# A change to a kernel

A Trainium2 kernel in Tile. Each change is traced through the code before it is run; then its result is given, and at the end why.

## The inputs

From the reference program:

~~~python
D_MODEL = 1024
BATCH = 1
SEQ = 512
DEPTH = 1
N_META = 16
POOL_WIDTH = D_MODEL // 2
POOL_WINDOWS = (2, 4, 8, 16)
POOL_GROUP = POOL_WIDTH // len(POOL_WINDOWS)
N_HEADS = 8
HEAD_DIM = 64
ATTN_WIDTH = N_HEADS * HEAD_DIM
Q_BLOCK = 128
RMS_EPS = 1e-6
IN_SIZES = (POOL_WIDTH, POOL_WIDTH, ATTN_WIDTH, ATTN_WIDTH, ATTN_WIDTH, ATTN_WIDTH, N_HEADS, D_MODEL, D_MODEL)
N_IN = 2 * POOL_WIDTH + 4 * ATTN_WIDTH + N_HEADS + 2 * D_MODEL
CHUNK = 64
TOKEN_BLOCK = 128
EPS = 1e-6
SB_HEADS = 8
SB_HEAD_DIM = 64
SB_WIDTH = SB_HEADS * SB_HEAD_DIM
MLA_HEADS = 8
MLA_NOPE_DIM = 64
MLA_ROPE_DIM = 32
MLA_QK_DIM = MLA_NOPE_DIM + MLA_ROPE_DIM
MLA_V_DIM = 64
MLA_Q_RANK = 384
MLA_KV_RANK = 256
MLA_WIDTH = MLA_HEADS * MLA_V_DIM
ROPE_THETA = 10000.0
MIX_WIDTH = SB_WIDTH + MLA_WIDTH
IN_SPLITS = (SB_WIDTH, 2 * SB_WIDTH, 3 * SB_WIDTH,
             3 * SB_WIDTH + MLA_Q_RANK,
             3 * SB_WIDTH + MLA_Q_RANK + MLA_KV_RANK)
PEER_HEADS = 8
PEER_N_KEYS = 128
def setup_inputs(seed=0):
    out = dict(first_inputs(seed))
    for name, value in second_inputs(seed + 1).items():
        if name != "x":
            out[name + "_2"] = value
    return out
def setup_inputs(seed=0):
    import zlib
    import numpy as np
    out = dict(_drawn_inputs(seed))
    spreads = {}
    factors = {'norm_g': 5.179,
     'attn_norm_2': 2.85,
     'cq_norm_2': 5.763,
     'ckv_norm_2': 3.749,
     'q_norm_2': 5.486,
     'k_norm_2': 6.265,
     'sb_out_norm_2': 5.436,
     'mla_out_norm_2': 5.411,
     'ffn_norm_2': 8.0,
     'peer_w_q_2': 5.318,
     'peer_sub_keys_2': 5.292,
     'peer_u_2': 5.856,
     'peer_v_2': 5.298}
    for name, (base, spread) in spreads.items():
        noise = np.random.default_rng([zlib.crc32(name.encode()), seed]).standard_normal(out[name].shape)
        drawn = base * np.exp(spread * noise) if base else spread * noise
        out[name] = __import__('jax').numpy.asarray(drawn.astype(out[name].dtype))
    for name, factor in factors.items():
        out[name] = (out[name] * factor).astype(out[name].dtype)
    return out
~~~

## The kernel

This version passes the check below. Parts that the changes do not touch are left out, as marked.

~~~python
import math
from contextlib import ExitStack
import numpy as np
import concourse.bass as bass
import concourse.tile as tile
from concourse import mybir
from concourse._compat import with_exitstack
F32 = mybir.dt.float32
F32R = mybir.dt.float32r
BF16 = mybir.dt.bfloat16
I32 = mybir.dt.int32
F16 = mybir.dt.float16
U32 = mybir.dt.uint32
AF = mybir.ActivationFunctionType
OP = mybir.AluOpType
# ... lines 16 to 25 left out
EPS = 1e-6
# ... lines 27 to 38 left out
def run_all(*gens):
    gens = [g for g in gens if g is not None]
    while gens:
        for g in list(gens):
            try:
                next(g)
# ... lines 45 to 50 left out
def hybrid_mla_peer_kernel(ctx: ExitStack, tc: tile.TileContext, x, meta, gains, rows, bforget, wf, w1v, w1u, poolw,
                           wup, wout, pos, w2v, w2u, wcq, wckv, wuq, wukv, wo, wpq, skT, uT, peer_u, peer_v, out, stop=None):
    nc = tc.nc
    V, S, G, PE = nc.vector, nc.scalar, nc.gpsimd, nc.tensor
# ... lines 55 to 58 left out
    strm = strm_stack.enter_context(tc.tile_pool(name="strm", bufs=2, side="right"))
    small = ctx.enter_context(tc.tile_pool(name="small", bufs=4))
    ps = ctx.enter_context(tc.tile_pool(name="ps", bufs=1, space=PSUM))
    ctx.enter_context(tc.manual_schedule())
    def bank(tag, bufs):
        return ps.tile([128, 512], F32, name=tag, tag=tag, bufs=bufs)
# ... lines 65 to 83 left out
    G.affine_select(ident, ident, pattern=[[1, 128]], compare_op=OP.is_equal, fill=0.0, base=0, channel_multiplier=-1)
# ... lines 85 to 94 left out
    lo_eng = {"e": V}
# ... lines 96 to 99 left out
            r = strm.tile([128, 2048], F32, name="wraw", tag="wraw")
# ... lines 101 to 103 left out
    def split_next():
        i = st["split"]
        if i < len(stream):
# ... lines 107 to 110 left out
            lo_eng["e"].tensor_tensor(lo[:, :n], r[:, :n], hi[:, :n].bitcast(F32), op=OP.subtract)
# ... lines 112 to 122 left out
    def ahead():
        if st["split"] <= st["use"]:
            split_next()
            load_next()
# ... lines 127 to 132 left out
        V.tensor_tensor(lo, src, hi.bitcast(F32), op=OP.subtract)
    def row_of(dst, name, eng=None):
        o, w = ROWS[name]
        (eng or nc.scalar).dma_start(dst, rows[:, o:o + w].to_broadcast([dst.shape[0], w]))
    def rstd_from_ss(ss, n, p=128, cols=1):
        t = small.tile([128, 8], F32, name="rs_t", tag="rs_t")
        r = small.tile([128, 8], F32, name="rs_r", tag="rs_r")
        V.tensor_scalar(t[:p, :cols], ss, 1.0 / n, EPS, op0=OP.mult, op1=OP.add)
# ... lines 141 to 143 left out
    def col_of(pool, src, n, p=128):
        ss = small.tile([128, 1], F32, name="ss", tag="ss")
        S.activation(junkb[:p, :n], src, AF.Square, accum_out=ss[:p])
        return rstd_from_ss(ss[:p], n, p)
# ... lines 148 to 151 left out
    def t_tile(u, m, rhs, nk, n=512, o=None):
        o = mm_bank() if o is None else o
        for k in range(nk):
            mm3(o[:, :n], sel_of(u, k, slice(m * 128, (m + 1) * 128)), rhs(k), k == 0, k == nk - 1)
        return o
    def mm_group(o, lhs, u, nk, k0=0, total=None):
        total = nk if total is None else total
        for k in range(nk):
            mm3(o, lhs(k0 + k), (u[0][:, k, :], u[1][:, k, :]), k0 + k == 0, k0 + k == total - 1)
    def tr_tile(src, cols, name="mm", bufs=2):
# ... lines 162 to 165 left out
    def tail(out_tile, a, b, c, tr, ev, after):
        out_tile(0); ahead(); a(0)
# ... lines 168 to 174 left out
    def weave(main, fill, every):
        i = 0
        live = True
        for _ in main:
            i += 1
            if live and int(i / every) > int((i - 1) / every):
                try:
                    next(fill)
# ... lines 183 to 186 left out
    def tok_proj(lhs, add, last):
        for n in range(2):
            acc = [bank("s", 2), bank("pt", 2), bank("s", 2), bank("pt", 2)]
            for kc in range(2):
# ... lines 191 to 196 left out
                for tt in range(TT):
                    one(tt)
                    if tt == 0:
                        ahead()
# ... lines 201 to 204 left out
    with ExitStack() as c1:
# ... lines 206 to 221 left out
        for tt in range(2, TT):
# ... lines 223 to 257 left out
        def v_tile(tt, kc):
# ... lines 259 to 261 left out
            if kc == 1:
                S.copy(vt[:, tt, :], bk[tt])
# ... lines 264 to 281 left out
        G.affine_select(bmask, bmask, pattern=[[-16, 4]], compare_op=OP.is_ge, fill=0.0, base=0, channel_multiplier=1)
        G.affine_select(bmask, bmask, pattern=[[16, 4]], compare_op=OP.is_ge, fill=0.0, base=15, channel_multiplier=-1)
# ... lines 284 to 291 left out
        G.affine_select(sel, sel, pattern=[[1, 8], [0, 128]], compare_op=OP.is_equal, fill=0.0, base=0, channel_multiplier=-1)
        S.activation(wf2[0], wf_t, AF.Copy)
        V.tensor_tensor(wf2[1], wf_t, wf2[0].bitcast(F32), op=OP.subtract)
# ... lines 295 to 297 left out
        V.tensor_tensor(eye2.rearrange("p (r m) -> p r m", r=4), ident[:32, 0:16].unsqueeze(1).to_broadcast([32, 4, 16]),
                        ident[:32, 16:32].unsqueeze(1).to_broadcast([32, 4, 16]), op=OP.add)
        v_tile(3, 1)
        o = mm_bank()
        for k in range(KD):
            for w in range(2):
                PE.matmul(o[:32, :], hL[:, k, :], uv[k // 4][w][:, k % 4, :], start=(k == 0 and w == 0), stop=(k == KD - 1 and w == 1))
            if k == 3:
                ahead()
# ... lines 307 to 310 left out
        def meta_v():
            o = mm_bank()
            PE.matmul(o[:64, :], eye2, vm, start=True, stop=True)
            V.tensor_tensor(vblk.rearrange("p u (h d) -> p u h d", h=4), o[:64, :].rearrange("p (u h d) -> p u h d", u=2, h=4),
                            bmask.unsqueeze(1).unsqueeze(3).to_broadcast([64, 2, 4, 64]), op=OP.mult)
# ... lines 316 to 329 left out
        for kc in range(2):
            u = unit(4, 512)
            for tt in range(TT):
                mm_group(acc[tt][:, :], lambda k: sel_of(hT, k, tok(tt)), u, 4, 4 * kc, 8)
                if tt == 0:
                    ahead()
                    if kc == 0:
                        meta_v()
                if kc == 1:
                    th = t1([128, 512], "th", bufs=2)
                    S.activation(th, acc[tt], AF.Tanh, scale=0.5)
# ... lines 341 to 355 left out
        S.activation(fa, fa, AF.Exp, scale=-1.0)
        S.activation(fa, fa, AF.Ln, bias=1.0)
        V.tensor_scalar(fz, fz, -1.0, 0.0, op0=OP.mult, op1=OP.max)
        V.tensor_tensor_scan(C, fz, fa, 0.0, op0=OP.add, op1=OP.add)
        qT = qk[:, :4 * T].rearrange("p (m t) -> p m t", m=4)
        kT = qk[:, 4 * T:].rearrange("p (m t) -> p m t", m=4)
        for uu in range(2):
            u = unit(8, 256)
            for m in range(2):
                o = t_tile(u, m, hx, 8)
                if m == 0:
                    ahead()
                S.activation(qT[:, 2 * uu + m, :], o, AF.Copy, scale=0.125)
        cb = tA([128, 8, 528], "cb", tag="cb")
        for h in range(H):
            b = bank("s" if h % 2 else "pt", 2)
            PE.matmul(b, sel[:, h, :], C[:, 16:528], start=True, stop=True)
            (S.copy if h % 2 else V.tensor_copy)(cb[:, h, 0:512], b)
# ... lines 374 to 377 left out
        for uu in range(2):
            u = unit(8, 256)
            meta_a("k", u)
            for m in range(2):
                o = t_tile(u, m, hx, 8)
                if m == 0:
                    ahead()
# ... lines 385 to 387 left out
        def half_tile(u, m, rhs, o, part, nk=8):
            for k in range(part * nk // 2, (part + 1) * nk // 2):
                mm3(o, sel_of(u, k, slice(m * 128, (m + 1) * 128)), rhs(k), k == 0, k == nk - 1)
        def fill1():
            for uu in range(2):
                u = unit(8, 256)
                meta_a("u", u)
                for m in range(2):
# ... lines 396 to 399 left out
                    if m == 0:
                        ahead()
# ... lines 402 to 406 left out
            for g in range(4):
# ... lines 408 to 426 left out
                if g % 2 == 0:
                    ahead()
                zp = t1([128, 512], "th", bufs=2)
                S.activation(zp, o, AF.Tanh, scale=0.5)
# ... lines 431 to 435 left out
            for uu in range(4):
                u = unit(8, 256)
                for m in range(2):
# ... lines 439 to 442 left out
                    if m == 0:
                        ahead()
                    S.activation(tg[:, 2 * uu + m, :], o, AF.Tanh, scale=0.5)
# ... lines 446 to 459 left out
        V.tensor_reduce(mnm, mt, axis=AX.X, op=OP.min)
        def att_a(qt, g):
            n = 128 * (qt + 1)
            sc = tB([128, 4, 528], "sc", tag="sc")
            sm = small.tile([128, 4], F32, name="sum1", tag="sum1")
            scs[qt, g], sums[qt, g] = sc, sm
            mn2 = small.tile([128, 4], F32, name="mn2", tag="mn2")
            G.tensor_copy(sc[:, :, 512:528], mt[:, qt, 4 * g:4 * g + 4, :])
            for hh in range(4):
# ... lines 469 to 475 left out
                S.activation(sc[:, hh, 512 - n:528], sc[:, hh, 512 - n:528], AF.Exp, scale=-1.0,
                             bias=mn2[:, hh:hh + 1], accum_out=sm[:, hh:hh + 1])
                yield
        def att_b(qt, g):
# ... lines 480 to 487 left out
            rs = small.tile([128, 4], F32, name="rs1", tag="rs1")
# ... lines 489 to 491 left out
            for hh in range(4):
# ... lines 493 to 496 left out
                (S.copy if hh % 2 else V.tensor_copy)(pts[:, :n], pt[:, :n])
# ... lines 498 to 505 left out
            V.tensor_tensor(zs, zs, rs.unsqueeze(2).to_broadcast([128, 4, 64]), op=OP.mult)
            V.tensor_tensor(zz[:, qt, g * 256:(g + 1) * 256], zz[:, qt, g * 256:(g + 1) * 256], av[:, :256], op=OP.mult)
            yield
        def attention1():
            steps = [(qt, g) for qt in range(4) for g in range(2)]
            prev = None
            for s in steps + [None]:
# ... lines 513 to 515 left out
                while done < 2:
                    done = 0
                    for gg in (ga, gb):
                        try:
                            next(gg)
# ... lines 521 to 531 left out
        for uu in range(4):
            u = unit(8, 256)
            for m in range(2):
                o = t_tile(u, m, hx, 8)
                if m == 0:
                    ahead()
                S.activation(ga_t[:, 2 * uu + m, :], o, AF.Tanh, scale=0.5)
# ... lines 539 to 549 left out
        for uu in range(4):
# ... lines 551 to 553 left out
            for m in range(2):
# ... lines 555 to 557 left out
                if m == 0:
                    ahead()
# ... lines 560 to 564 left out
                S.activation(mg[0][:, d, :], m1, AF.Copy, scale=0.5)
                V.scalar_tensor_tensor(mg[1][:, d, :], m1, 0.5, mg[0][:, d, :].bitcast(F32), op0=OP.mult, op1=OP.subtract)
        for tt in range(TT):
# ... lines 568 to 572 left out
        ssq = {tt: small.tile([128, 2, 2], F32, name="ssq", tag="ssq") for tt in range(TT)}
        def add_half(tt, n, a):
            d = xres[:, tt, n * 512:(n + 1) * 512]
            V.tensor_tensor(d, d, a, op=OP.add)
            S.activation(junkb[:, :512], d, AF.Square, accum_out=ssq[tt][:, n, 0:1])
            V.tensor_tensor(d, d, frow[:, n * 512:(n + 1) * 512], op=OP.mult)
            S.activation(junkb[:, :512], d, AF.Square, accum_out=ssq[tt][:, n, 1:2])
        uv2 = []
        def last1(one, acc):
            bks = {}
            def b_(tt):
                s2 = small.tile([128, 2], F32, name="s2", tag="s2")
                p2_ = small.tile([128, 2], F32, name="pp", tag="pp")
                V.tensor_tensor(s2, ssq[tt][:, 0, :], ssq[tt][:, 1, :], op=OP.add)
                V.tensor_scalar(p2_[:, 0:1], s2[:, 0:1], 1.0 / D, EPS, op0=OP.mult, op1=OP.add)
                V.tensor_scalar(s2[:, 0:1], p2_[:, 0:1], EPS, None, op0=OP.mult)
# ... lines 589 to 597 left out
                bks[tt] = [tr_tile(xs[:, tt, :], range(4 * kk, 4 * kk + 4), *names[kk]) for kk in range(2)]
            def ev_(tt):
                for kk in range(2):
                    sl = (slice(None), slice(4 * kk, 4 * kk + 4), tok(tt))
                    split_evac(h2[0][sl], h2[1][sl], bks[tt][kk].rearrange("p (k t) -> p k t", k=4))
            vacc = []
            def after(tt):
                if tt == 0:
                    uv2.append(unit(4, 512))
                vacc.append(bank("s" if tt % 2 else "pt", 2))
                mm_group(vacc[tt][:, :], lambda k: sel_of(h2, k, tok(tt)), uv2[0], 4, 0, 8)
                if tt == 1:
                    ahead()
                if tt < 3:
                    return
                u = unit(4, 512)
                for t in range(TT):
                    mm_group(vacc[t][:, :], lambda k: sel_of(h2, k, tok(t)), u, 4, 4, 8)
                    if t == 0:
                        ahead()
                    S.copy(sv[:, t, :], vacc[t])
            tail(one, lambda tt: add_half(tt, 1, acc[tt]), b_, c_, tr_, ev_, after)
        for _ in tok_proj(lambda k, sl: sel_of(mg, k, sl), lambda tt, a: add_half(tt, 0, a), last1):
            pass
        for tt in range(TT):
            S.activation(xres[:, tt, :], xres[:, tt, :], AF.Copy, scale=rr[:, tt, 0:1])
    if stop == 1:
        for tt in range(TT):
            nc.sync.dma_start(out[tok(tt), :], xres[:, tt, :])
        return
    with ExitStack() as c2:
        p2 = c2.enter_context(tc.tile_pool(name="p2", bufs=1))
        def t2(shape, name, dt=F32, tag=None, bufs=None):
            return p2.tile(shape, dt, name=name, tag=tag or name, bufs=bufs)
        hx = lambda k: (h2[0][:, k, :], h2[1][:, k, :])
        sq = tB([128, 4, T], "sq", tag="sc")
        sk = tB([128, 4, T], "sk", tag="sc")
        def sqk(dst, scl):
            for uu in range(2):
                u = unit(8, 256)
                for m in range(2):
                    o = t_tile(u, m, hx, 8)
                    if m == 0:
                        ahead()
                    S.activation(dst[:, 2 * uu + m, :], o, AF.Copy, scale=scl)
        posi = t2([128, TT], "posi", I32)
        nc.scalar.dma_start(posi, pos)
        mrow = t2([128, 192], "mrow")
        row_of(mrow, "qk")
        crow = t2([128, 640], "crow")
        row_of(crow, "ckv")
        posf = t2([128, TT], "posf")
        V.tensor_copy(posf, posi)
        invf = t2([128, 16], "invf")
        for j in range(16):
            G.memset(invf[:, j:j + 1], INV_FREQ[j])
        sqk(sq, 0.125)
        ang = t2([128, TT, 16], "ang")
        V.tensor_tensor(ang, posf.unsqueeze(2).to_broadcast([128, TT, 16]),
                        invf.unsqueeze(1).to_broadcast([128, TT, 16]), op=OP.mult)
        cs = t2([128, 2, TT, 16], "cs")
        rn = t2([128, TT, 16], "rn")
        C1, C2 = 6.28125, 0.0019350051879882812
        C3 = 2.0 * math.pi - C1 - C2
        MAGIC = 12582912.0
        for w in range(2):
            d = cs[:, w]
            V.tensor_scalar(rn, ang, 1.0 / (2.0 * math.pi), 0.25 if w == 0 else 0.0, op0=OP.mult, op1=OP.add)
            V.tensor_scalar(rn, rn, MAGIC, MAGIC, op0=OP.add, op1=OP.subtract)
            V.scalar_tensor_tensor(d, rn, -C1, ang, op0=OP.mult, op1=OP.add)
            V.scalar_tensor_tensor(d, rn, -C2, d, op0=OP.mult, op1=OP.add)
            V.scalar_tensor_tensor(d, rn, -C3, d, op0=OP.mult, op1=OP.add)
            if w == 0:
                V.tensor_scalar(d, d, math.pi / 2.0, None, op0=OP.add)
            V.tensor_scalar(d, d, 3.1415925, -3.1415925, op0=OP.min, op1=OP.max)
            S.activation(d, d, AF.Sin)
        V.tensor_scalar(mrow[:, 0:96], mrow[:, 0:96], 96.0 ** -0.5, None, op0=OP.mult)
        S.preload_act_table_set("natural_log_exp_and_others")
        sqk(sk, 1.0)
        so_ = tA([128, 2, TT, T], "so", tag="cb")
# ... lines 678 to 685 stand in the diff
        def rope_ops(dst, src, tt, heads):
            c = cs[:, 0, tt, :].unsqueeze(1).to_broadcast([128, heads, 16])
            s = cs[:, 1, tt, :].unsqueeze(1).to_broadcast([128, heads, 16])
            ra = t2([128, 8, 16], "ra", bufs=2)[:, :heads]
            rb = t2([128, 8, 16], "rb", bufs=2)[:, :heads]
            a, b = src[:, :, 0:16], src[:, :, 16:32]
            G.tensor_tensor(ra, a, c, op=OP.mult)
            G.tensor_tensor(rb, b, s, op=OP.mult)
            ra2 = t2([128, 8, 16], "ra", bufs=2)[:, :heads]
            rb2 = t2([128, 8, 16], "rb", bufs=2)[:, :heads]
            G.tensor_tensor(ra2, a, s, op=OP.mult)
# ... lines 697 to 707 stand in the diff
            def cq_tile(us, tt):
                o = mm_bank()
                mm_group(o[:, :384], lat(tt), us[0], 4, 0, 8)
                yield
                mm_group(o[:, :384], lat(tt), us[1], 4, 4, 8)
                r = col_of(p2, o[:, :384], 384)
                cn["q", tt] = t2([128, 384], "cqn", bufs=2)
                V.scalar_tensor_tensor(cn["q", tt], o[:, :384], r, crow[:, 0:384], op0=OP.mult, op1=OP.mult)
                yield
            def ck_tile(us, tt):
                o = mm_bank()
                mm_group(o[:, :288], lat(tt), us[0], 4, 0, 8)
                yield
                mm_group(o[:, :288], lat(tt), us[1], 4, 4, 8)
                S.activation(junkb[:, :32], o[:, 256:288], AF.Square, accum_out=sspe[:, tt:tt + 1])
                r = col_of(p2, o[:, :256], 256)
                kgt = t2([128, 32], "kgt", bufs=2)
                V.tensor_tensor(kgt, o[:, 256:288], mrow[:, 96 + 64:192], op=OP.mult)
                cn["k", tt] = t2([128, 256], "ckn", bufs=2)
                V.scalar_tensor_tensor(cn["k", tt], o[:, :256], r, crow[:, 384:640], op0=OP.mult, op1=OP.mult)
                rope_ops(krot[:, tt, :].unsqueeze(1), kgt.unsqueeze(1), tt, 1)
                yield
            def c_T(which, dst, tt):
                src = cn.pop((which, tt))
                nk = src.shape[1] // 128
                b = tr_tile(src, range(nk))
                split_evac(dst[:, 0, :, tok(tt)], dst[:, 1, :, tok(tt)], b[:, :nk * 128].rearrange("p (k t) -> p k t", k=nk))
                yield
            def uq_half(us, tt, n):
                if n == 0:
                    cn["qn", tt] = t2([128, 8, 96], "qn", bufs=3)
# ... lines 739 to 756 stand in the diff
            def uk_half(u, tt, n):
                if n == 0:
                    cn["kn", tt] = t2([128, 8, 96], "qn", bufs=3)
                kn = cn["kn", tt]
                o = mm_bank()
                for k in range(2):
# ... lines 763 to 776 stand in the diff
                ss8 = small.tile([128, 8], F32, name="ss8", tag="ss8")
# ... lines 778 to 783 stand in the diff
                yield
            def heads_T(which, tt, hg):
                if which not in mqk:
                    mqk[which] = tA([96, 8, T], "m" + which, tag="qk" if which == "qn" else "vz")
                src, dst = cn[which, tt], mqk[which]
                b = mm_bank()
                for hh in range(4):
                    PE.transpose(b[:96, tok(hh)], src[:, 4 * hg + hh, :], ident)
                bv = b[:96, :].rearrange("p (h t) -> p h t", h=4)
                (S.copy if hg else V.tensor_copy)(dst[:, 4 * hg:4 * hg + 4, tok(tt)], bv)
                yield
            us = [unit(4, 384), unit(4, 384)]
            yield from cq_tile(us, 0)
            yield from cq_tile(us, 1)
            yield from c_T("q", cq2, 0)
            yield from cq_tile(us, 2)
            yield from c_T("q", cq2, 1)
            yield from cq_tile(us, 3)
            us = [unit(4, 288), unit(4, 288)]
            yield from c_T("q", cq2, 2)
            yield from ck_tile(us, 0)
            yield from c_T("q", cq2, 3)
            yield from ck_tile(us, 1)
            yield from c_T("k", ck2, 0)
            yield from ck_tile(us, 2)
            yield from c_T("k", ck2, 1)
            yield from ck_tile(us, 3)
            us = [unit(3, 384), unit(3, 384)]
            yield from uq_half(us, 0, 0)
            yield from c_T("k", ck2, 2)
            yield from uq_half(us, 0, 1)
            yield from c_T("k", ck2, 3)
            for tt in range(1, TT):
# ... lines 817 to 852 stand in the diff
            return bank("mi", 1) if i % 3 == 2 else bank("s", 2)
        def z_bank4(i):
            return (mm_bank if i % 2 else lambda: bank("s", 2))()
        def a_T(i, f, qt, heads, pts):
            n = 128 * (qt + 1)
            pt = bank("pt", 2)
            for gi in range(len(heads)):
                for j in range(qt + 1):
                    c = gi * n + j * 128
                    PE.transpose(pt[:, c:c + 128], f[:, c:c + 128], ident)
            w = len(heads) * n
            pts[i] = t2([128, 512], "pts", bufs=2)
            (S.copy if i % 2 else V.tensor_copy)(pts[i][:, :w], pt[:, :w])
        def a_V(i, qt, heads, pts, src, avs):
            n = 128 * (qt + 1)
            if qt not in avs:
                avs[qt] = bank("av", 1)
            for gi, h in enumerate(heads):
                for j in range(qt + 1):
                    c = gi * n + j * 128
                    PE.matmul(avs[qt][:, h * 64:(h + 1) * 64], pts[i][:, c:c + 128], src[:, j, h * 64:(h + 1) * 64],
                              start=(j == 0), stop=(j == qt))
            pts.pop(i)
        def sb_attention():
            steps = [(0, (0, 2, 4, 6)), (0, (1, 3, 5, 7)), (1, (0, 2)), (1, (4, 6)), (1, (1, 3)), (1, (5, 7))]
            steps += [(qt, (h,)) for qt in (2, 3) for h in range(H)]
            n_ = len(steps)
            zs, es, ms, fs, pts, avs = {}, {}, {}, {}, {}, {}
            def scores(i):
                qt, heads = steps[i]
                n = 128 * (qt + 1)
                z = zs[i] = z_bank(i)
                for gi, h in enumerate(heads):
                    pr = slice(64 * (h % 2), 64 * (h % 2) + 64)
                    PE.matmul(z[:, gi * n:(gi + 1) * n], sq[pr, h // 2, tok(qt)], sk[pr, h // 2, 0:n], start=True, stop=False)
                    PE.matmul(z[:, (gi + 1) * n - 128:(gi + 1) * n], identb, mask_s, start=False, stop=True)
            def left(i):
                return len(steps[i][1]) * 128 * (steps[i][0] + 1)
            scores(0)
            for i in range(n_ + 3):
                if i + 1 < n_:
                    scores(i + 1)
                if i < n_:
                    w = left(i)
                    es[i] = t2([128, 512], "sbe", bufs=2)
                    ms[i] = t2([128, 512], "sbm", bufs=2)
                    S.activation(es[i][:, :w], zs[i][:, :w], AF.Abs)
                    V.tensor_scalar(ms[i][:, :w], zs[i][:, :w], 0.0, None, op0=OP.max)
                    S.activation(es[i][:, :w], es[i][:, :w], AF.Exp, scale=-1.0)
                yield
                if 0 <= i - 1 < n_:
                    p = i - 1
                    qt, heads = steps[p]
                    n, w = 128 * (qt + 1), left(p)
                    f = fs[p] = t2([128, 512], "sbf", bufs=3)
                    for gi in range(len(heads)):
                        rv_ = slice((gi + 1) * n - 1, gi * n - 1 if gi else None, -1)
                        V.tensor_tensor_scan(f[:, rv_], ms[p][:, rv_], es[p][:, rv_], 0.0, op0=OP.add, op1=OP.add)
                    V.tensor_tensor(f[:, :w], zs[p][:, :w], f[:, :w], op=OP.subtract)
                    zs.pop(p), es.pop(p), ms.pop(p)
                if i < n_:
                    S.activation(es[i][:, :w_of(i)], es[i][:, :w_of(i)], AF.Ln, bias=1.0)
                if 0 <= i - 2 < n_:
                    a_T(i - 2, fs.pop(i - 2), *steps[i - 2], pts)
                yield
                if 0 <= i - 1 < n_:
                    w = left(i - 1)
                    S.activation(fs[i - 1][:, :w], fs[i - 1][:, :w], AF.Exp)
                if 0 <= i - 3 < n_:
                    qt, heads = steps[i - 3]
                    a_V(i - 3, qt, heads, pts, sv, avs)
                    if i - 3 == n_ - 1 or steps[i - 2][0] != qt:
                        V.tensor_copy(sso[:, qt, :], avs.pop(qt))
                yield
# ... lines 927 to 933 stand in the diff
        row_of(mix, "mix")
        row_of(frow2, "ffn")
        mxs = (tB([128, 4, T], "mxs_hi", F32R, tag="sc"), tB([128, 4, T], "mxs_lo", F32R, tag="sc"))
        mxm = (tB([128, 4, T], "mxm_hi", F32R, tag="ut"), t2([128, 4, T], "mxm_lo", F32R, tag="cq"))
        todo = []
        keep = {}
        def o_norm(src, key, half, dst, tt):
            def n0():
                keep[key] = col_of(p2, src, T)
            def n1():
                V.scalar_tensor_tensor(src, src, keep.pop(key), mix[:, half * 512:(half + 1) * 512], op0=OP.mult, op1=OP.mult)
            def n2():
                b = tr_tile(src, range(4), "mi", 1)
                split_evac(dst[0][:, :, tok(tt)], dst[1][:, :, tok(tt)], b.rearrange("p (k t) -> p k t", k=4))
            return [n0, n1, n2]
        def ml_attention():
            steps = [(0, (0, 1, 2, 3)), (0, (4, 5, 6, 7)), (1, (0, 1)), (1, (2, 3)), (1, (4, 5)), (1, (6, 7))]
            steps += [(qt, (h,)) for qt in (2, 3) for h in range(H)]
            n_ = len(steps)
            zs, fs, pts, avs, sm = {}, {}, {}, {}, {}
            def scores(i):
                qt, heads = steps[i]
                n = 128 * (qt + 1)
                z = zs[i] = z_bank4(i)
                for gi, h in enumerate(heads):
                    PE.matmul(z[:, gi * n:(gi + 1) * n], mqT[:, h, tok(qt)], mkT[:, h, 0:n], start=True, stop=False)
                    PE.matmul(z[:, (gi + 1) * n - 128:(gi + 1) * n], identb, mask_k, start=False, stop=True)
            for i in range(3):
                scores(i)
            for i in range(n_ + 2):
                if i + 3 < n_:
                    scores(i + 3)
                if i < n_:
                    qt, heads = steps[i]
                    n, w, nh = 128 * (qt + 1), w_of(i), len(heads)
                    if qt not in sm:
                        sm[qt] = small.tile([128, 8], F32, name="sm8", tag="sm8")
                    nm = small.tile([128, 4], F32, name="nm", tag="nm")
                    V.tensor_reduce(nm[:, :nh], zs[i][:, :w].rearrange("p (h n) -> p h n", h=nh), axis=AX.X, op=OP.max,
                                    negate=True)
                    f = fs[i] = t2([128, 512], "sbf", bufs=3)
                    for gi, h in enumerate(heads):
                        S.activation(f[:, gi * n:(gi + 1) * n], zs[i][:, gi * n:(gi + 1) * n], AF.Exp,
                                     bias=nm[:, gi:gi + 1], accum_out=sm[qt][:, h:h + 1])
                    zs.pop(i)
                yield
                if 0 <= i - 1 < n_:
                    a_T(i - 1, fs.pop(i - 1), *steps[i - 1], pts)
                yield
                if 0 <= i - 2 < n_:
                    qt, heads = steps[i - 2]
                    a_V(i - 2, qt, heads, pts, mv, avs)
                    if i - 2 == n_ - 1 or steps[i - 1][0] != qt:
                        av = avs.pop(qt)
                        rs = small.tile([128, 8], F32, name="rs8", tag="rs8")
                        ml = t2([128, 512], "mlo", tag="sbe", bufs=2)
                        V.reciprocal(rs, sm[qt])
                        V.tensor_tensor(ml.rearrange("p (h d) -> p h d", h=8), av.rearrange("p (h d) -> p h d", h=8),
                                        rs.unsqueeze(2).to_broadcast([128, 8, 64]), op=OP.mult)
                        todo.extend(o_norm(ml, ("m", qt), 1, mxm, qt))
                yield
        for qt in range(TT):
            todo.extend(o_norm(sso[:, qt, :], ("s", qt), 0, mxs, qt))
        cnt = 0
        for _ in ml_attention():
            cnt += 1
            if todo and cnt % 2 == 0:
                todo.pop(0)()
        while len(todo) > 1:
            todo.pop(0)()
        h3 = (tA([128, 8, T], "h3_hi", F32R, tag="qk"), tA([128, 8, T], "h3_lo", F32R, tag="vz"))
        xt3 = tA([128, TT, D], "xt", tag="cb")
        xt0 = xt3[:, 0, :]
        ssf = {tt: small.tile([128, 2], F32, name="ssf", tag="ssf") for tt in range(TT)}
        rsf = {}
        def add_half2(tt, n, a):
            d = xres[:, tt, n * 512:(n + 1) * 512]
            V.tensor_tensor(d, d, a, op=OP.add)
            S.activation(junkb[:, :512], d, AF.Square, accum_out=ssf[tt][:, n:n + 1])
        def last2(one, acc):
            bks = {}
            def b_(tt):
                s2 = small.tile([128, 1], F32, name="s2f", tag="s2f")
# ... lines 1017 to 1035 left out
        for tt in range(TT):
# ... lines 1037 to 1052 left out
    G.iota(iota, pattern=[[1, 128]], base=0, channel_multiplier=0, allow_small_or_imprecise_dtypes=True)
# ... lines 1054 to 1073 left out
    held = {}
# ... lines 1075 to 1102 left out
    for tt in range(1, TT):
# ... lines 1104 to 1129 left out
    def route(h, banks):
# ... lines 1131 to 1141 left out
        V.tensor_tensor(cand[:, :, 0:16], s0[:, :, 0:1].to_broadcast([128, TT, 16]), s1, op=OP.add)
        V.tensor_tensor(cand[:, :, 16:NS].rearrange("p t (a b) -> p t a b", a=15),
                        s0[:, :, 1:16].unsqueeze(3).to_broadcast([128, TT, 15, 8]),
                        s1[:, :, 0:8].unsqueeze(2).to_broadcast([128, TT, 15, 8]), op=OP.add)
# ... lines 1146 to 1159 left out
        V.tensor_copy(row, rc[:, 0].unsqueeze(3).to_broadcast([128, TT, 16, 2]))
        V.tensor_tensor(col, rc[:, 1].unsqueeze(3).to_broadcast([128, TT, 16, 2]),
                        m8.unsqueeze(3).to_broadcast([128, TT, 16, 2]), op=OP.add)
# ... lines 1163 to 1166 left out
        for nm, dst, code, table, w, e in work:
            for tt in range(TT):
                V.tensor_tensor(e[:, tt].rearrange("p r (k s) -> p r k s", s=2),
                                code[:, tt].unsqueeze(2).to_broadcast([128, 16, w // 2, 2]),
                                iota[:, 0:w].rearrange("p (k s) -> p k s", s=2).unsqueeze(1).to_broadcast([128, 16, w // 2, 2]),
                                op=OP.is_equal)
        for nm, dst, code, table, w, e in work:
            V.tensor_tensor(e, e, table.unsqueeze(2).to_broadcast([128, TT, 16, w]), op=OP.mult)
# ... lines 1175 to 1187 left out
    lo_eng["e"] = G
    for h in range(8):
        u = unit(8, 256)
        banks = []
        for m in range(2):
            o = t_tile(u, m, hx, 8)
            if m == 0:
                ahead()
            q = tR([128, T], "q", bufs=2)
            S.copy(q, o)
# ... lines 1198 to 1216 left out
    V.tensor_tensor(gg, best, best[:, :, :, 0:1].to_broadcast([128, TT, 8, 16]), op=OP.subtract)
    S.activation(gg, gg, AF.Exp)
    sm = tR([128, TT, 8], "psm")
    V.tensor_reduce(sm, gg, axis=AX.X, op=OP.add)
    V.reciprocal(sm, sm)
    V.tensor_tensor(gg, gg, sm.unsqueeze(3).to_broadcast([128, TT, 8, 16]), op=OP.mult)
# ... lines 1223 to 1225 left out
    for tt in range(1, TT):
# ... lines 1227 to 1230 left out
        bc = lambda n: b[:, tok(n)].unsqueeze(2).to_broadcast([128, 128, 2])
        S.copy(I2[:, sl, :], bc(0))
        S.copy(J2[:, sl, :], bc(1))
        S.activation(g2[:, 0, sl, :], bc(2), AF.Copy, scale=16384.0)
# ... lines 1235 to 1243 left out
    NB = 16
    def build(p, b16):
# ... lines 1246 to 1249 left out
        V.tensor_tensor(oh, J2[:, t0:t0 + NB, :].unsqueeze(2).to_broadcast([128, NB, 16, 2]),
                        js.unsqueeze(1).to_broadcast([128, NB, 16, 2]), op=OP.is_equal)
        bb = tV([128, 2, NB, 16, 2], "bb", F16, bufs=2)
        for c in range(2):
            V.tensor_tensor(bb[:, c], oh, g2[:, c, t0:t0 + NB, :].unsqueeze(2).to_broadcast([128, NB, 16, 2]), op=OP.mult)
        for q in range(2):
            aa = tV([128, 8, 64, 2], "aa", F16, bufs=4)
            ta = t0 + 8 * q
            V.tensor_tensor(aa, I2[:, ta:ta + 8, :].unsqueeze(2).to_broadcast([128, 8, 64, 2]),
                            iota.rearrange("p (a s) -> p a s", s=2).unsqueeze(1).to_broadcast([128, 8, 64, 2]),
# ... lines 1260 to 1264 left out
    def build_mm(job):
# ... lines 1266 to 1273 left out
        ov = o.rearrange("p (t j) -> p j t", t=NB)
        for q in range(2):
            n = (n0 + 16 * q) % 48
            S.activation(Gr[n // 16][:, :, t0:t0 + NB], ov[:, 16 * q:16 * q + 16, :], AF.Copy, scale=1.0 / 16384.0)
# ... lines 1278 to 1312 left out
        V.tensor_tensor(gl, gl, gslot(j), op=OP.mult)
# ... lines 1314 to 1316 left out
        V.tensor_tensor(lo, gl, hi.bitcast(F32), op=OP.subtract)
# ... lines 1318 to 1320 left out
        for tt in range(3):
# ... lines 1322 to 1383 left out
    for tt in range(3):
# ... lines 1385 to 1449 left out
~~~

## The check

Each version is built for the chip and then run in the instruction-level simulator with its race detector on. The run must end, and the outputs must be finite and agree with the reference within bounds. A version can fail by a data race, a semaphore race, a deadlock, NaN or inf, wrong values, a read of memory that it has not written, or a refusal by the build. The simulator fills memory that was never written with NaN and refuses most reads of bytes that still belong to an earlier tile. Tile gives a tile its slot at its first write; tiles of one tag take their slots in the order in which the code first writes them, while other ready work may be reordered; a deadlock over slots is found when the kernel is built. The race detector takes semaphore waits and drains, with what follows from them, as order. Queue order serves between TensorE's matmuls and transposes, except in the row-tile case below; on another engine it does not order a compute instruction's write after an earlier compute instruction's read, whatever the distance. It also counts as data races, when nothing orders them, two engines on one PSUM bank and 32-partition quadrant, reads included; two matmuls from different row tiles of one tiling mode into one bank and quadrant; and two Pool instructions in which different Q7 cores both read or both write the same 16 partitions, the cores being counted from each operand's start partition. A wait on an engine's compute instruction covers its earlier compute instructions. Most reads of SBUF or PSUM bytes last written under another tensor's name are refused, padding included.

## Change 1, to the kernel above

~~~diff
--- before.py
+++ after.py
@@ -678,8 +678,6 @@
         sso, mv = so_[:, 0], so_[:, 1]
         cq2 = t2([128, 2, 3, T], "cq2", F32R, tag="cq")
         ck2 = t2([128, 2, 2, T], "ck2", F32R, tag="ck")
-        eps_t = t2([128, 1], "eps_t")
-        V.memset(eps_t, EPS)
         krot = t2([128, TT, 32], "krot")
         sspe = t2([128, TT], "sspe")
         mqk = {}
@@ -697,11 +695,6 @@
             G.tensor_tensor(rb2, b, c, op=OP.mult)
             G.tensor_tensor(dst[:, :, 0:16], ra, rb, op=OP.subtract)
             G.tensor_tensor(dst[:, :, 16:32], ra2, rb2, op=OP.add)
-        def rstd8(ss8):
-            r8 = small.tile([128, 8], F32, name="r8", tag="r8")
-            S.activation(r8, ss8, AF.Ln, bias=eps_t, scale=1.0 / 96)
-            S.activation(r8, r8, AF.Exp, scale=-0.5)
-            return r8
         def prep():
             cn = {}
             lat = lambda tt: (lambda k: sel_of(h2, k, tok(tt)))
@@ -739,18 +732,20 @@
                 q = cn["qn", tt]
                 o = mm_bank()
                 mm_group(o[:, :384], lambda k: (cq2[:, 0, k, tok(tt)], cq2[:, 1, k, tok(tt)]), us[n], 3)
-                S.copy(q[:, 4 * n:4 * n + 4, :], o[:, :384].rearrange("p (h d) -> p h d", h=4))
-                if n == 1:
-                    sqq = t2([128, 8, 96], "sqq", bufs=1)
-                    G.tensor_tensor(sqq, q, q, op=OP.mult)
-                    G.tensor_tensor(q, q, mrow[:, 0:96].unsqueeze(1).to_broadcast([128, 8, 96]), op=OP.mult)
-                    cn["ss", tt] = sqq
+                ov = o[:, :384].rearrange("p (h d) -> p h d", h=4)
+                if n == 0:
+                    cn["ss", tt] = t2([128, 8, 96], "sqq", bufs=1)
+                S.copy(q[:, 4 * n:4 * n + 4, :], ov)
+                S.activation(cn["ss", tt][:, 4 * n:4 * n + 4, :], ov, AF.Square)
+                G.tensor_tensor(q[:, 4 * n:4 * n + 4, :], q[:, 4 * n:4 * n + 4, :],
+                                mrow[:, 0:96].unsqueeze(1).to_broadcast([128, 4, 96]), op=OP.mult)
                 yield
             def q_norm(tt):
                 q = cn["qn", tt]
                 ss8 = small.tile([128, 8], F32, name="ss8", tag="ss8")
                 V.tensor_reduce(ss8, cn.pop(("ss", tt)), axis=AX.X, op=OP.add)
                 r = rstd_from_ss(ss8, 96, cols=8)
+                yield
                 V.tensor_tensor(q, q, r.unsqueeze(2).to_broadcast([128, 8, 96]), op=OP.mult)
                 rope_ops(q[:, :, 64:96], q[:, :, 64:96], tt, 8)
                 yield
@@ -763,14 +758,13 @@
                     mm3(o, (ck2[:, 0, k, tok(tt)], ck2[:, 1, k, tok(tt)]), sel_of(u, k, slice(n * 512, (n + 1) * 512)),
                         k == 0, k == 1)
                 ov = o.rearrange("p (h d) -> p h d", h=4)
+                if n == 0:
+                    cn["ss", tt] = t2([128, 8, 96], "sqq", bufs=1)
                 S.copy(kn[:, 4 * n:4 * n + 4, 0:64], ov[:, :, 0:64])
+                S.activation(cn["ss", tt][:, 4 * n:4 * n + 4, 0:64], ov[:, :, 0:64], AF.Square)
                 V.tensor_copy(mv[:, tt, n * 256:(n + 1) * 256].rearrange("p (h d) -> p h d", h=4), ov[:, :, 64:128])
-                if n == 1:
-                    sqq = t2([128, 8, 96], "sqq", bufs=1)
-                    G.tensor_tensor(sqq[:, :, 0:64], kn[:, :, 0:64], kn[:, :, 0:64], op=OP.mult)
-                    G.tensor_tensor(kn[:, :, 0:64], kn[:, :, 0:64],
-                                    mrow[:, 96:160].unsqueeze(1).to_broadcast([128, 8, 64]), op=OP.mult)
-                    cn["ss", tt] = sqq
+                G.tensor_tensor(kn[:, 4 * n:4 * n + 4, 0:64], kn[:, 4 * n:4 * n + 4, 0:64],
+                                mrow[:, 96:160].unsqueeze(1).to_broadcast([128, 4, 64]), op=OP.mult)
                 yield
             def k_norm(tt):
                 kn = cn["kn", tt]
@@ -778,6 +772,7 @@
                 V.tensor_reduce(ss8, cn.pop(("ss", tt))[:, :, 0:64], axis=AX.X, op=OP.add)
                 V.tensor_scalar(ss8, ss8, sspe[:, tt:tt + 1], None, op0=OP.add)
                 rb = rstd_from_ss(ss8, 96, cols=8).unsqueeze(2)
+                yield
                 V.tensor_tensor(kn[:, :, 0:64], kn[:, :, 0:64], rb.to_broadcast([128, 8, 64]), op=OP.mult)
                 G.tensor_tensor(kn[:, :, 64:96], krot[:, tt, :].unsqueeze(1).to_broadcast([128, 8, 32]),
                                 rb.to_broadcast([128, 8, 32]), op=OP.mult)
@@ -817,36 +812,40 @@
                 if tt == 3:
                     yield from heads_T("qn", 0, 0)
                     yield from heads_T("qn", 0, 1)
+                nq = q_norm(tt - 1)
+                next(nq)
                 yield from uq_half(us, tt, 0)
-                yield from q_norm(tt - 1)
+                yield from nq
                 yield from uq_half(us, tt, 1)
             u = unit(2, 1024)
+            nq = q_norm(3)
+            next(nq)
             yield from heads_T("qn", 1, 0)
             yield from heads_T("qn", 1, 1)
-            yield from q_norm(3)
+            yield from nq
             yield from heads_T("qn", 2, 0)
             yield from heads_T("qn", 2, 1)
             yield from uk_half(u, 0, 0)
             yield from uk_half(u, 0, 1)
+            nk = k_norm(0)
+            next(nk)
+            yield from heads_T("qn", 3, 0)
             yield from uk_half(u, 1, 0)
-            yield from heads_T("qn", 3, 0)
-            yield from k_norm(0)
+            yield from nk
+            yield from heads_T("qn", 3, 1)
             yield from uk_half(u, 1, 1)
-            yield from heads_T("qn", 3, 1)
-            yield from uk_half(u, 2, 0)
-            yield from k_norm(1)
-            yield from heads_T("kn", 0, 0)
-            yield from uk_half(u, 2, 1)
-            yield from heads_T("kn", 0, 1)
-            yield from uk_half(u, 3, 0)
-            yield from k_norm(2)
-            yield from heads_T("kn", 1, 0)
-            yield from uk_half(u, 3, 1)
-            ahead()
-            yield from heads_T("kn", 1, 1)
-            yield from heads_T("kn", 2, 0)
-            yield from k_norm(3)
-            yield from heads_T("kn", 2, 1)
+            for tt in (1, 2, 3):
+                nk = k_norm(tt)
+                next(nk)
+                yield from heads_T("kn", tt - 1, 0)
+                if tt < 3:
+                    yield from uk_half(u, tt + 1, 0)
+                yield from nk
+                yield from heads_T("kn", tt - 1, 1)
+                if tt < 3:
+                    yield from uk_half(u, tt + 1, 1)
+                if tt == 2:
+                    ahead()
             yield from heads_T("kn", 3, 0)
             yield from heads_T("kn", 3, 1)
         def z_bank(i):
@@ -927,7 +926,9 @@
         def w_of(i):
             qt = 0 if i < 2 else 1 if i < 6 else 2 if i < 14 else 3
             return 384 if qt == 2 else 512
+        lo_eng["e"] = G
         weave(sb_attention(), prep(), 1)
+        lo_eng["e"] = V
         mqT, mkT = mqk["qn"], mqk["kn"]
         rows2 = t2([128, 2, D], "rows2", tag="ck")
         mix, frow2 = rows2[:, 0, :], rows2[:, 1, :]
~~~

### Trace

1. The hunks in order.
 - Hunk 1 drops `eps_t` and its memset (pool p2).
 - Hunk 2 drops `rstd8`, which used small tag `r8`.
 - Hunk 3: `uq_half` takes its `sqq` tile (p2, bufs=1) at n == 0, squares on ScalarE from the PSUM bank, and applies the gain per half on Pool. `q_norm` gains a yield after the rstd.
 - Hunk 4: `uk_half` does the same over columns 0:64.
 - Hunk 5: `k_norm` gains a yield.
 - Hunk 6 reorders the calls in `prep` and starts the norms by `next`.
 - Hunk 7 sets `lo_eng["e"] = G` around the weave, then back to V.

2. Does anything still read `eps_t` or `rstd8`? The shown `q_norm` and `k_norm` already called `rstd_from_ss(ss8, 96, cols=8)`, whose first line uses the constant EPS. That function stands outside the c2 block and takes no eps tile. No printed line names either after the change. Lines 1017 to 1035 are left out, so nothing is concluded from them.

3. Are the new operands legal? `S.activation(cn["ss", tt][:, 4 * n:4 * n + 4, :], ov, AF.Square)` reads fp32 PSUM and writes fp32 SBUF, both [128, 4, 96]. ScalarE may read PSUM. The Pool multiply takes `q` and `mrow`, both in SBUF, with shape [128, 4, 96]. The Trainium skill's PSUM page bars GpSimd from PSUM, and no new Pool operand lies there. In `uk_half` the bank holds 4 heads of 128, and `ov[:, :, 0:64]` matches [128, 4, 64]. Square already ran in this phase through `col_of`.

4. Are all the `sqq` bytes written before being read? For q, n = 0 writes heads 0:4 and n = 1 writes heads 4:8, all 96 columns, and the reduce reads all of it. For k, each half writes columns 0:64 of four heads, and the reduce reads `[:, :, 0:64]`. Columns 64:96 are never read. The value is the square of the projection before gain, as before, because ScalarE squares the bank rather than `q`.

5. Can the single `sqq` slot block? Each new tile must be first written after the old tile's reduce in the code.
 - q: halves (0,0) and (0,1) fill tile 0. At tt = 1, `next(nq)` runs q_norm(0) through its reduce, then `uq_half(us, 1, 0)` writes tile 1. tt = 2 reduces 1 then writes 2; tt = 3 reduces 2 then writes 3.
 - After `u = unit(2, 1024)`, `next(nq)` reduces q tile 3, and `uk_half(u, 0, 0)` comes later.
 - k: k_norm(0) starts before `uk_half(u, 1, 0)`. Loop tt = 1 reduces k1 then writes k2; tt = 2 reduces k2 then writes k3; tt = 3 reduces k3 and writes nothing.
 Each handover has its last reader earlier in the code. The slot passes from V's read to S's write, a cross-engine order that Tile's release supplies.

6. Three slots of tag `qn` serve qn0..3 then kn0..3. qn3 takes the slot of qn0, whose two `heads_T` stand at the top of the tt = 3 trip. kn0 takes qn1's: both transposes precede `uk_half(u, 0, 0)`. kn1 takes qn2's: both are before. kn2 takes qn3's: `heads_T("qn", 3, 1)` comes before the loop, and `uk_half(u, 2, 0)` is in trip 1. kn3 takes kn0's: `heads_T("kn", 0, 1)` is in trip 1, `uk_half(u, 3, 0)` in trip 2. No first write waits on a later reader.

7. Does a transpose read a tile before its norm is finished? qn0, qn1 and qn2 finish in trips 1, 2 and 3 through `yield from nq`, ahead of their transposes. qn3's `yield from nq` precedes `heads_T("qn", 3, 0)`. kn0's tail precedes the loop; kn(tt-1)'s tail ran in the previous trip; kn3's tail in trip 3 precedes the last two transposes. The Pool gain on both halves precedes V's `q` multiply in the code and overlaps its bytes, so Tile orders it. All heads get written.

8. Now `r` lives across a yield. Small tags `rs_t`, `rs_r` have 4 slots. Between the first and second part of `q_norm` come `uq_half` or `heads_T`; for `k_norm`, `heads_T` and `uk_half`. None calls `rstd_from_ss`, and the printed `sb_attention` takes no tile of pool small. The key ("ss", tt) is popped for q before the k half sets it again.

9. Does the number of trips in the weave change? Each norm had one yield; now it has two, the first taken by a bare `next` and the second passed out by `yield from`. The total passed out stays equal. A bare `next` on a fresh generator stops at its first yield, so no StopIteration arises.

10. PSUM: S.copy, S Square and V's `mv` copy touch one bank. S and V on one bank collide unless ordered; they are accesses to one tensor `o`, and the Trainium skill's PSUM page asks for ordering by bank and quadrant. Tile serializes two engines on a bank within a tensor, and the next taker of the `mm` bank waits on its release. The new Square falls under the same tracking.

11. `lo_eng["e"] = G` moves `lo_eng["e"].tensor_tensor(lo[:, :n], r[:, :n], hi[:, :n].bitcast(F32), op=OP.subtract)` to Pool. `r` is the SBUF tile `wraw`, and `hi` and `lo` feed the PE as weights, so they are in SBUF. The routing loop issues the same instruction on G. Operands start at partition 0 with 128 rows, so each Q7 core keeps to its own 16 partitions. `split_evac` reads PSUM; its subtract is written with V directly, not through `lo_eng`.

12. Could the Pool split close a cycle? Its slot waits concern matmuls of earlier units. `ahead()` in trip tt = 2 still follows `uk_half(u, 3, 1)`, the last use of the (2, 1024) unit, and the earlier `unit` calls keep their places among their users. Pool work in front of the split depends only on code issued earlier. No cycle appears.

13. Weighing: space falls by `eps_t` and `r8`, and no value changes beyond rounding. The riskiest new access is ScalarE's Square into the one-slot `sqq` while the previous row's reduce is due; `next(nq)` / `next(nk)` ahead of each n == 0 half closes it. The printed lines show no fault, so the forecast is that the version passes.

Verdict before the run: it passes the check (chance of passing: 88 in 100).

### Result

The version passed the check.

## Why change 1 passed

A near version deadlocked:

~~~text
DeadlockException: Deadlock detected!
Tile wraw_4257 (needed by I-4258, InstDMACopy from kernel.py::101) is waiting for a slot of tag 'wraw' (without tag= or offset=, a tile's tag is its name) of pool 'strm' (bufs=2); all of that tag's slots are held by wraw_3945, wraw_3951.
Tile sqq_4031 (needed by I-4033, InstActivation from kernel.py::739) is waiting for a slot of tag 'sqq' (without tag= or offset=, a tile's tag is its name) of pool 'p2' (bufs=1); all of that tag's slots are held by sqq_3964.
[cut]
~~~

From that version to this one:

~~~diff
--- before.py
+++ after.py
@@ -746,4 +746,5 @@
                 V.tensor_reduce(ss8, cn.pop(("ss", tt)), axis=AX.X, op=OP.add)
                 r = rstd_from_ss(ss8, 96, cols=8)
+                yield
                 V.tensor_tensor(q, q, r.unsqueeze(2).to_broadcast([128, 8, 96]), op=OP.mult)
                 rope_ops(q[:, :, 64:96], q[:, :, 64:96], tt, 8)
@@ -772,4 +773,5 @@
                 V.tensor_scalar(ss8, ss8, sspe[:, tt:tt + 1], None, op0=OP.add)
                 rb = rstd_from_ss(ss8, 96, cols=8).unsqueeze(2)
+                yield
                 V.tensor_tensor(kn[:, :, 0:64], kn[:, :, 0:64], rb.to_broadcast([128, 8, 64]), op=OP.mult)
                 G.tensor_tensor(kn[:, :, 64:96], krot[:, tt, :].unsqueeze(1).to_broadcast([128, 8, 32]),
@@ -811,34 +813,38 @@
                     yield from heads_T("qn", 0, 0)
                     yield from heads_T("qn", 0, 1)
+                nq = q_norm(tt - 1)
+                next(nq)
                 yield from uq_half(us, tt, 0)
-                yield from q_norm(tt - 1)
+                yield from nq
                 yield from uq_half(us, tt, 1)
             u = unit(2, 1024)
+            nq = q_norm(3)
+            next(nq)
             yield from heads_T("qn", 1, 0)
             yield from heads_T("qn", 1, 1)
-            yield from q_norm(3)
+            yield from nq
             yield from heads_T("qn", 2, 0)
             yield from heads_T("qn", 2, 1)
             yield from uk_half(u, 0, 0)
             yield from uk_half(u, 0, 1)
+            nk = k_norm(0)
+            next(nk)
+            yield from heads_T("qn", 3, 0)
             yield from uk_half(u, 1, 0)
-            yield from heads_T("qn", 3, 0)
-            yield from k_norm(0)
+            yield from nk
+            yield from heads_T("qn", 3, 1)
             yield from uk_half(u, 1, 1)
-            yield from heads_T("qn", 3, 1)
-            yield from uk_half(u, 2, 0)
-            yield from k_norm(1)
-            yield from heads_T("kn", 0, 0)
-            yield from uk_half(u, 2, 1)
-            yield from heads_T("kn", 0, 1)
-            yield from uk_half(u, 3, 0)
-            yield from k_norm(2)
-            yield from heads_T("kn", 1, 0)
-            yield from uk_half(u, 3, 1)
-            ahead()
-            yield from heads_T("kn", 1, 1)
-            yield from heads_T("kn", 2, 0)
-            yield from k_norm(3)
-            yield from heads_T("kn", 2, 1)
+            for tt in (1, 2, 3):
+                nk = k_norm(tt)
+                next(nk)
+                yield from heads_T("kn", tt - 1, 0)
+                if tt < 3:
+                    yield from uk_half(u, tt + 1, 0)
+                yield from nk
+                yield from heads_T("kn", tt - 1, 1)
+                if tt < 3:
+                    yield from uk_half(u, tt + 1, 1)
+                if tt == 2:
+                    ahead()
             yield from heads_T("kn", 3, 0)
             yield from heads_T("kn", 3, 1)
~~~

The weak place is tag `sqq`, which has `bufs=1`. The change moves its first write from the n == 1 half to the n == 0 half, in `S.activation(cn["ss", tt][:, 4 * n:4 * n + 4, :], ov, AF.Square)`. The slot is freed only by the reduce of the previous tile in `q_norm` or `k_norm`. `next(nq)` and `next(nk)`, with the new `yield` after `rstd_from_ss`, put that reduce ahead of the next first write.

The near version still called `uq_half(us, tt, 0)` before `q_norm(tt - 1)`. The second tile therefore asked for the slot while the reduce that frees it came later in code order. The message names this: `sqq_4031`, needed by an InstActivation in `uq_half`, waits on `sqq_3964`; the pair is likely tt = 1 and tt = 0. The `wraw` wait is likely a consequence.

In the kernel before the change, the same `bufs=1` was safe because `sqq` was first written at n == 1, after `q_norm(tt - 1)` and after the matching `k_norm`.

The rule comes from the check's text, the message and the kernel's `tc.manual_schedule()`: tiles of one tag take slots in code order, here each engine also issues its instructions in code order, and a slot deadlock is found at build. The near version gave no program, so nothing reached a chip.

The trace in hindsight. The forecast was right. Step 5 decided it: it ran the `sqq` handovers for q0 to q3 and k0 to k3 and found each reduce ahead of the next first write. One clause of step 13 is false: space does not fall by `r8`, because nothing called `rstd8` in the kernel before the change, so no tile of that tag was ever taken there; only `eps_t` is saved. Step 2 also misplaces EPS, which stands in the first instruction of `rstd_from_ss`, its third line. Neither slip touches the forecast. Step 11 rested partly on left-out lines: that `hi` and `lo` are PE weights in SBUF, and that `split_evac` holds the printed V subtract, since its `def` line is not printed. Step 12's claim that no cycle arises through the split on Pool also leaned on left-out lines. The simulator pass settles both doubts for the check, though not for the chip.

To carry over. Under `tc.manual_schedule()`, when a change moves the first write of a one-slot tile earlier, list for every trip the last reader of the previous tile and check that it is issued before that write in code order.
